# A change to a kernel

A Trainium2 kernel in Tile. Each change is traced through the code before it is run; then its result is given, and at the end why.

## The inputs

From the reference program:

~~~python
D_MODEL = 1024
BATCH = 1
SEQ = 512
DEPTH = 1
GRID_W = 64
CTX_LEN = 256
CONV_WIDTH = D_MODEL // 2
RET_HEADS = 4
RET_HEAD_DIM = (D_MODEL - CONV_WIDTH) // RET_HEADS
RET_WIDTH = RET_HEADS * RET_HEAD_DIM
MIX_WIDTH = CONV_WIDTH + RET_WIDTH
RET_CHUNK = 128
ROPE_BASE = 10000.0
N_EXPERTS = 16
EC_CAPACITY_FACTOR = 2
D_EXPERT = 2 * D_MODEL
RMS_EPS = 1e-6
GN_EPS = 1e-6
SPLITS = (CONV_WIDTH, CONV_WIDTH, CONV_WIDTH, RET_WIDTH, RET_WIDTH, RET_WIDTH, RET_WIDTH)
IN_COLS = sum(SPLITS)
SPLIT_IDX = tuple(int(s) for s in np.cumsum(SPLITS)[:-1])
kernel_name = "hybrid_conv_retention_ec_moe_dit"
_drawn_inputs = setup_inputs
def setup_inputs(seed: int = 0) -> dict:
    key = jax.random.key(seed)
    ks = jax.random.split(key, 22)
    f32 = jnp.float32
    def nrm(k, shape, scale):
        return jax.random.normal(k, shape, f32) * scale
    decay_base = jnp.log(2.0 ** (5.0 + jnp.arange(RET_HEADS, dtype=f32)) - 1.0)
    return {
        "x": nrm(ks[0], (BATCH, SEQ, D_MODEL), 1.0),
        "c": nrm(ks[1], (BATCH, D_MODEL), 1.0),
        "ctx": nrm(ks[2], (BATCH, CTX_LEN, D_MODEL), 1.0),
        "c_ctx": nrm(ks[3], (D_MODEL,), 1.0),
        "w_ada": nrm(ks[4], (DEPTH, D_MODEL, 6 * D_MODEL), 0.5 * D_MODEL ** -0.5),
        "b_ada": nrm(ks[5], (DEPTH, 6 * D_MODEL), 0.02),
        "pre_mix_g": 1.0 + nrm(ks[6], (DEPTH, D_MODEL), 0.05),
        "post_mix_g": 1.0 + nrm(ks[7], (DEPTH, D_MODEL), 0.05),
        "pre_ffn_g": 1.0 + nrm(ks[8], (DEPTH, D_MODEL), 0.05),
        "post_ffn_g": 1.0 + nrm(ks[9], (DEPTH, D_MODEL), 0.05),
        "w_in": nrm(ks[10], (DEPTH, D_MODEL, IN_COLS), D_MODEL ** -0.5),
        "conv_w": nrm(ks[11], (DEPTH, 3, CONV_WIDTH), 3.0 ** -0.5),
        "conv_b": nrm(ks[12], (DEPTH, CONV_WIDTH), 0.02),
        "ret_decay_logit": decay_base[None, None, :] + nrm(ks[13], (DEPTH, 2, RET_HEADS), 0.1),
        "ret_norm_g": 1.0 + nrm(ks[14], (DEPTH, RET_WIDTH), 0.05),
        "w_out": nrm(ks[15], (DEPTH, MIX_WIDTH, D_MODEL), MIX_WIDTH ** -0.5),
        "w_router": nrm(ks[16], (DEPTH, D_MODEL, N_EXPERTS), D_MODEL ** -0.5),
        "b_router": nrm(ks[17], (DEPTH, N_EXPERTS), 0.01),
        "w_gate": nrm(ks[18], (DEPTH, N_EXPERTS, D_MODEL, D_EXPERT), D_MODEL ** -0.5),
        "w_up": nrm(ks[19], (DEPTH, N_EXPERTS, D_MODEL, D_EXPERT), D_MODEL ** -0.5),
        "w_down": nrm(ks[20], (DEPTH, N_EXPERTS, D_EXPERT, D_MODEL), D_EXPERT ** -0.5),
    }
def setup_inputs(seed=0):
    import zlib
    import numpy as np
    out = dict(_drawn_inputs(seed))
    spreads = {}
    factors = {'post_ffn_g': 3.822, 'conv_b': 3.106, 'b_router': 3.761}
    for name, (base, spread) in spreads.items():
        noise = np.random.default_rng([zlib.crc32(name.encode()), seed]).standard_normal(out[name].shape)
        drawn = base * np.exp(spread * noise) if base else spread * noise
        out[name] = __import__('jax').numpy.asarray(drawn.astype(out[name].dtype))
    for name, factor in factors.items():
        out[name] = (out[name] * factor).astype(out[name].dtype)
    return out
~~~

## The kernel

This version passes the check below. Parts that the changes do not touch are left out, as marked.

~~~python
from collections import deque
from contextlib import ExitStack
import numpy as np
import concourse.bass as bass
import concourse.tile as tile
from concourse import mybir
from concourse._compat import with_exitstack
F32 = mybir.dt.float32
F32R = mybir.dt.float32r
I32 = mybir.dt.int32
AF = mybir.ActivationFunctionType
ALU = mybir.AluOpType
AX = mybir.AxisListType
PSUM = bass.MemoryType.PSUM
D = 1024
N = 512
NB = N // 128
M = 256
MB = M // 128
KC = D // 128
H = 4
HD = 128
E = 16
CAP = 64
F = 2048
GW = 64
# ... lines 27 to 30 left out
for _n, _w in (("c", 8), ("cc", 8), ("b_ada", 48), ("pre_mix", 8), ("post_mix", 8), ("pre_ffn", 8),
               ("post_ffn", 8), ("conv_w", 12), ("conv_b", 4), ("ret_g", 4), ("lam", 8), ("b_r", 16),
               ("w_r", 128), ("ident", 128), ("slot", 64), ("sel", 16)):
# ... lines 34 to 36 left out
def block_kernel(ctx: ExitStack, tc: tile.TileContext, sm_d, crow_d, rope_d, x_d, ctx_d, ada_d, adat_d, wh_d, wc_d, wo_d,
                 wg_d, wu_d, wd_d, out_d):
    nc = tc.nc
    PE, ACT, DVE, POOL, SP = nc.tensor, nc.scalar, nc.vector, nc.gpsimd, nc.sync
    ctx.enter_context(tc.manual_schedule())
    mm = PE.matmul
    MUL, ADD, SUB = ALU.mult, ALU.add, ALU.subtract
    const = ctx.enter_context(tc.tile_pool(name="const", bufs=1))
    arena = ctx.enter_context(tc.tile_pool(name="arena", bufs=1))
    mix_sb, mix_ps = ExitStack(), ExitStack()
    tmpp = mix_sb.enter_context(tc.tile_pool(name="mixtmp", bufs=1))
    pp = mix_ps.enter_context(tc.tile_pool(name="mixps", bufs=1, space=PSUM))
    def slot(i, shape, dtype=F32, name=None):
        return arena.tile(shape, dtype, tag=f"slot{i}", name=name or f"slot{i}")
    free = deque()
# ... lines 52 to 65 stand in the diff
                pump()
    class Direct:
        def __init__(self, out, src):
            self.out, self.src = out, src
        def load(self):
            SP.dma_start(out=self.out, in_=self.src)
    def pump():
        while pending and (free or isinstance(pending[0], Direct)):
            pending.popleft().load()
    def queue(shape, srcs):
        p = Piece(shape, srcs)
        pending.append(p)
        return p
    ada = {}
    whead = [[None, None] for _ in range(H)]
    wconv = [[None, None] for _ in range(H)]
    def q_ada(i):
        ada[i] = [queue([128, 4, 512], [(None, ada_d[i, :, 4 * h:4 * h + 4])]) for h in range(2)]
    def q_head(g, hs=(0, 1)):
        for h in hs:
            whead[g][h] = queue([128, 4, 512], [(None, wh_d[g, :, 4 * h:4 * h + 4])])
    def q_conv(g, hs=(0, 1)):
        for h in hs:
            wconv[g][h] = queue([128, 4, 384], [(None, wc_d[g, :, 4 * h:4 * h + 4])])
    sm = const.tile([128, _NCOL], F32, name="sm")
    rope = tmpp.tile([128, 6, 192], F32, name="rope")
    crow = tmpp.tile([128, D], F32, name="crow")
    xs0 = [slot(11, [128, 2, D], name="x01"), slot(12, [128, 2, D], name="x23")]
    cxt = slot(13, [128, 2, D], name="ctxraw")
# ... lines 95 to 105 left out
    for b in range(MB):
        pending.append(Direct(cxt[:, b], ctx_d[b * 128:(b + 1) * 128]))
    pending.append(Direct(rope, rope_d))
    pending.append(Direct(crow, crow_d))
    def q_order(names):
        for nm in names.split():
            kind, g, h = nm[0], int(nm[1:-1]), "ab".index(nm[-1])
            if kind == "a":
# ... lines 114 to 120 stand in the diff
            for j in range(4)]
    wgate, wup, wdown = [], [], []
    for e in range(E):
        wgate.append([queue([128, F], [(None, wg_d[e, 128 * k:128 * k + 128])]) for k in range(8)])
        wup.append([queue([128, F], [(None, wu_d[e, 128 * k:128 * k + 128])]) for k in range(8)])
        if e < E - 1:
            wdown.append([queue([128, 2, D], [(None, wd_d[e, 256 * k:256 * k + 256].rearrange("(c p) d -> p c d", c=2))])
                          for k in range(8)])
        else:
            def src(r, n, k):
                return wd_d[e, r:r + 128 * n, 512 * (k // 4):512 * (k // 4) + 512].rearrange("(c p) d -> p c d", c=n)
            wdown.append([queue([128, 4, 512], [(None, src(512 * (k % 4), 4, k))]) for k in range(7)])
            wdown[e].append(queue([128, 4, 512], [(slice(c, c + 1), src(1536 + 128 * c, 1, 7)) for c in range(4)]))
    free.extend([6, 7, 8, 9, 10, 14])
    pump()
    def col(name):
        a, b = _COLS[name]
        return sm[:, a:b]
    ident = col("ident")
    wr = col("w_r").rearrange("p (k e) -> p k e", k=KC)
    def bank(shape=(128, 512)):
        return pp.tile(list(shape), F32, tag="m", name="m", bufs=3)
    hcount = [0]
    def hbank(i=None, shape=(128, 512)):
        if i is None:
            i = hcount[0] % 4
            hcount[0] += 1
        return pp.tile(list(shape), F32, tag=f"h{i}", name=f"h{i}")
    mhalf = const.tile([128, 8], F32, name="mhalf")
    DVE.memset(mhalf, -0.5)
    def rsqrt(out, ms, eps, ms2=None):
        if ms2 is None:
            DVE.tensor_scalar(out, ms, eps, None, op0=ADD)
        else:
            DVE.tensor_scalar(out, ms, ms2, eps, op0=ADD, op1=ADD)
        POOL.tensor_tensor(out, out, mhalf[:, :out.shape[1]], op=ALU.pow)
    crep = const.tile([128, KC, 32], F32, name="crep")
    for s, nm in ((0, "c"), (1, "cc")):
        ACT.activation(crep[:, :, 16 * s:16 * s + 16], col(nm).unsqueeze(2).to_broadcast([128, KC, 16]), AF.Silu)
    b1 = const.tile([128, 8], F32, name="b1")
    DVE.tensor_scalar(b1, col("b_ada")[:, 8:16], 1.0, None, op0=ADD)
# ... lines 162 to 164 left out
    def decay_logs():
        lt = tmpp.tile([128, 4, 8], F32, tag="yn", name="lt")
        DVE.scalar_tensor_tensor(lt[:, 0], col("lam"), -1.0, col("lam"), op0=MUL, op1=ALU.max)
        ACT.activation(lt[:, 1], lt[:, 0], AF.Exp, scale=-1.0)
        DVE.tensor_scalar(lt[:, 2], lt[:, 1], 2.0, None, op0=ADD)
# ... lines 170 to 172 left out
        DVE.tensor_scalar(lt[:, 3], lt[:, 2], 2.0 / 17.0, 2.0 / 15.0, op0=MUL, op1=ADD)
        for n in (13, 11, 9, 7, 5, 3, 1):
            DVE.tensor_tensor(lt[:, 3], lt[:, 3], lt[:, 2], MUL)
            DVE.tensor_scalar(lt[:, 3], lt[:, 3], 2.0 / n, None, op0=ADD)
        DVE.tensor_tensor(lt[:, 3], lt[:, 3], lt[:, 1], MUL)
        DVE.tensor_scalar(lt[:, 0], col("lam"), -1.0, 0.0, op0=MUL, op1=ALU.max)
        DVE.tensor_tensor(lgn, lt[:, 0], lt[:, 3], ADD)
# ... lines 180 to 196 stand in the diff
        n = len(blocks)
        junk = tmpp.tile([128, D], F32, tag="rtmp", name="junk")
        for b, t in enumerate(blocks):
            ACT.activation(junk, t, AF.Square, scale=1.0 / 32.0, accum_out=msx[:, c0 + b:c0 + b + 1])
        rsqrt(rsx[:, c0:c0 + n], msx[:, c0:c0 + n], 1e-6)
        for b, t in enumerate(blocks):
            DVE.tensor_scalar(t, t, rsx[:, c0 + b:c0 + b + 1], None, op0=MUL)
    sc1 = const.tile([128, KC, 2], F32, name="sc1")
    sh1 = const.tile([128, KC, 2], F32, name="sh1")
    def small_bank():
        return pp.tile([128, 512], F32, tag="hc", name="sb")
    def ada_slice(i):
        ps = small_bank()
        for k in range(KC):
            w = ada[i][k // 4].t[:, k % 4]
            for j in range(4):
                mm(ps[32 * j:32 * j + 32, 0:128], crep[:, k], w[:, 128 * j:128 * j + 128],
                   start=(k == 0), stop=(k == KC - 1), tile_position=(0, 32 * j), skip_group_check=True)
            if k % 4 == 3:
                ada[i][k // 4].done()
        sb = tmpp.tile([128, 128], F32, tag="yn", name="adasb")
        ACT.copy(sb, ps[:, 0:128])
        yield
        PE.transpose(ps[:, 128:256], sb, ident)
# ... lines 221 to 224 left out
        DVE.tensor_tensor(sc1[:, k], v[:, 2:4], bc(b1), ADD)
        DVE.tensor_tensor(sh1[:, k], v[:, 0:2], bc(col("b_ada")), ADD)
        DVE.tensor_tensor(sc1[:, k], sc1[:, k], bc(col("pre_mix")), MUL)
        yield
        los = []
        for k in (2 * i, 2 * i + 1):
            ps = small_bank() if i else bank()
            for b in range(NB):
                PE.transpose(ps[:, 128 * b:128 * b + 128], xs0[b // 2][:, b % 2, 128 * k:128 * k + 128], ident)
            t = tmpp.tile([128, N], F32, tag=("cu", "cy")[k % 2], name="t")
            los.append(split_mod(t, ps, hxh[k // 4][:, k % 4], hxl[k // 4][:, k % 4], k, 0))
            if i:
                los.pop()()
                yield
        if los:
# ... lines 240 to 257 stand in the diff
    hxl = [slot(i, [128, 4, N], F32R, name="hxl") for i in (2, 3)]
    hch = slot(4, [128, KC, M], F32R, name="hch")
    hcl = slot(5, [128, KC, M], F32R, name="hcl")
    def split_mod(t, ps, hi, lo, k, s):
        DVE.tensor_scalar(t, ps, sc1[:, k, s:s + 1], sh1[:, k, s:s + 1], op0=MUL, op1=ADD)
        ACT.activation(hi, ps, AF.Identity, scale=sc1[:, k, s:s + 1], bias=sh1[:, k, s:s + 1])
        return lambda: DVE.tensor_tensor(lo, t, hi.bitcast(F32), SUB)
    def c_chunks(i, ps):
        for j, k in enumerate((2 * i, 2 * i + 1)):
            for b in range(MB):
                PE.transpose(ps[:, 256 * j + 128 * b:256 * j + 128 * b + 128], cxt[:, b, 128 * k:128 * k + 128], ident)
        t = tmpp.tile([128, 2, M], F32, tag=("rtmp", "yn")[i % 2], name="t")
        s = [split_mod(t[:, j], ps[:, 256 * j:256 * j + 256], hch[:, 2 * i + j], hcl[:, 2 * i + j], 2 * i + j, 1)
             for j in range(2)]
        return lambda: [lo() for lo in s]
    wseq = [(whead[1], 512), (wconv[1], 384), (whead[2], 512), (wconv[2], 384),
            (whead[3], 512), (wconv[3], 384)]
    wseq = [(g, k, 0, width) for g, width in wseq for k in range(KC)]
    c0s, h0s = [[(g, k, 0, w) for k in range(KC)] for g, w in ((wconv[0], 384), (whead[0], 512))]
    wseq = ([w for k in (0, 2, 4, 6) for s in (c0s, h0s) for w in s[k:k + 2]]
            + [(whead[0], k, 128, 256) for k in range(KC)] + wseq)
    wdone = deque()
    ahead = [1]
    def w_fill():
        while wseq and len(wdone) < ahead[0] and wseq[0][0][wseq[0][1] // 4].t is not None:
            g, k, at, width = wseq.pop(0)
            raw = g[k // 4].t[:, k % 4, at:at + width]
            hi = tmpp.tile([128, 512], F32R, tag="whi", name="whi", bufs=3)[:, :width]
            lo = tmpp.tile([128, 512], F32R, tag="wlo", name="wlo", bufs=3)[:, :width]
            ACT.copy(hi, raw)
            POOL.tensor_tensor(lo, raw, hi.bitcast(F32), SUB)
            if k % 4 == 3 and not (g is whead[0] and at == 0):
                g[k // 4].done()
            wdone.append((hi, lo))
    def w_next():
        w_fill()
        return wdone.popleft()
    head_data = {}
    def ctx_mm(pc, k, hi, lo):
        ch, cl = hch[:, k], hcl[:, k]
        for b in range(MB):
            s = slice(128 * b, 128 * b + 128)
            mm(pc[:, b], ch[:, s], hi, start=(k == 0 and b == 0), stop=False, skip_group_check=True)
            mm(pc[:, b], cl[:, s], hi, start=False, stop=False, skip_group_check=True)
            mm(pc[:, b], ch[:, s], lo, start=False, stop=(k == KC - 1 and b == 1), skip_group_check=True)
    def head_steps(g, first=(0, 1, 2, 3), later_ctx=False):
        ph = [hbank(b) for b in range(NB)]
        if not later_ctx:
            pc = pp.tile([128, MB, 256], F32, tag="hc", name="pc")
        for k in range(KC):
            hi, lo = w_next()
            xh, xl = hxh[k // 4][:, k % 4], hxl[k // 4][:, k % 4]
            for b in (first if k == 0 else range(NB)):
                s = slice(128 * b, 128 * b + 128)
                mm(ph[b], xh[:, s], hi, start=(k == 0), stop=False)
                mm(ph[b], xl[:, s], hi, start=False, stop=False)
                mm(ph[b], xh[:, s], lo, start=False, stop=(k == KC - 1))
            if not later_ctx:
                ctx_mm(pc, k, hi[:, 128:384], lo[:, 128:384])
            if k < KC - 1 or later_ctx:
                yield
        if later_ctx:
            pc = pp.tile([128, MB, 256], F32, tag="hc", name="pc")
            for k in range(KC):
                ctx_mm(pc, k, *w_next())
        qkv = tmpp.tile([128, NB, 384], F32, tag="qkv", name="qkv")
        gate = tmpp.tile([128, NB, 128], F32, tag="gate", name="gate", bufs=2)
        kv = tmpp.tile([128, MB, 256], F32, tag="kv", name="kv")
        rt = tmpp.tile([128, NB, 2, 128], F32, tag="rtmp", name="rt")
        v = [tmpp.tile([128, 6, 128], F32R, tag=f"v{s}", name="v") for s in range(2)]
        for b in range(NB):
            ACT.copy(qkv[:, b], ph[b][:, 0:384])
            ACT.activation(gate[:, b], ph[b][:, 384:512], AF.Silu)
        ACT.copy(kv, pc)
# ... lines 332 to 339 left out
        DVE.tensor_tensor(qk, qk, rt.rearrange("p b z e -> p b (z e)"), ADD)
        ACT.copy(v[0][:, 2:6], qkv[:, :, 256:384])
# ... lines 342 to 344 left out
        DVE.tensor_tensor(k4, k4, cos[:, 0:2].unsqueeze(2).to_broadcast([128, 2, 2, 64]), MUL)
        DVE.tensor_tensor(k4, k4, r4, ADD)
        ACT.copy(v[0][:, 0:2], kv[:, :, 128:256])
        DVE.tensor_tensor(v[1][:, 2:6], qkv[:, :, 256:384], v[0][:, 2:6].bitcast(F32), SUB)
        DVE.tensor_tensor(v[1][:, 0:2], kv[:, :, 128:256], v[0][:, 0:2].bitcast(F32), SUB)
        head_data[g] = (qkv, gate, kv, v)
        yield
# ... lines 352 to 362 stand in the diff
        for b in range(NB):
            PE.transpose(ps[:, 128 * b:128 * b + 128], qkv[:, b, 0:128], ident)
        ACT.copy(qt[0], ps)
        DVE.tensor_tensor(qt[1], ps, qt[0].bitcast(F32), SUB)
        yield
        for lo, n, src in ((2, NB, lambda b: qkv[:, b, 128:256]), (0, MB, lambda b: kv[:, b, 0:128])):
            ps = bank([128, n, 128])
            for b in range(n):
                PE.transpose(ps[:, b], src(b), ident)
            ACT.mul(kt[0][:, lo:lo + n], ps, KSCALE)
            DVE.scalar_tensor_tensor(kt[1][:, lo:lo + n], ps, KSCALE, kt[0][:, lo:lo + n].bitcast(F32), op0=MUL, op1=SUB)
        yield
        sc = {}
        py = None
        def scores(j):
            ps = bank()
            mm(ps, kt[0][:, j], qt[0], start=True, stop=False)
            mm(ps, kt[0][:, j], qt[1], start=False, stop=False)
            mm(ps, kt[1][:, j], qt[0], start=False, stop=True)
            hi = tmpp.tile([128, N], F32R, tag="shi", name="shi", bufs=2)
            lo = tmpp.tile([128, N], F32R, tag="slo", name="slo", bufs=2)
            t = tmpp.tile([128, N], F32, tag="sf", name="sf")
            d = dc[:, 128 - 128 * j:640 - 128 * j] if j < 2 else dl[:, 384 - 128 * (j - 2):896 - 128 * (j - 2)]
            DVE.tensor_tensor(t, ps, d, MUL)
            ACT.copy(hi, t)
            DVE.tensor_tensor(lo, t, hi.bitcast(F32), SUB)
            sc[j] = hi, lo
        def values(j, start, stop):
            hi, lo = sc[j]
            mm(py, v[0][:, j], hi, start=start, stop=False)
            mm(py, v[1][:, j], hi, start=False, stop=False)
            mm(py, v[0][:, j], lo, start=False, stop=stop)
        order = [2, 3, 4, 5, 0, 1]
        for i in range(8):
            if i < 6:
                scores(order[i])
            if i >= 2:
# ... lines 400 to 410 stand in the diff
            PE.transpose(ps[:, b], yt[:, 128 * b:128 * b + 128], ident)
        st = tmpp.tile([128, NB, 6], F32, tag="bst", name="bst")
        mv = tmpp.tile([128, NB, 2], F32, tag="bmv", name="bmv")
        rs = tmpp.tile([128, NB], F32, tag="brs", name="brs")
        for b in range(NB):
            DVE.bn_stats(st[:, b], ps[:, b])
# ... lines 417 to 424 stand in the diff
        DVE.tensor_tensor(yn, yn, gate, MUL)
        if h < H - 1:
            ACT.activation(warm, mhalf[:, 0:1], AF.Silu)
        yield
        yield
        ps = bank()
        for b in range(NB):
            PE.transpose(ps[:, 128 * b:128 * b + 128], yn[:, b], ident)
        g = col("ret_g")[:, h:h + 1]
        t = tmpp.tile([128, N], F32, tag="yt", name="rt32")
        ACT.mul(mixt["r"][0][:, h], ps, g)
        DVE.tensor_scalar(t, ps, g, None, op0=MUL)
        split_out(t, mixt["r"], h)
        yield
    def conv_steps(g, between=None):
        ps = [bank() if g == 0 else hbank(t) for t in range(3)]
        for k in range(KC):
            hi, lo = w_next()
            xh, xl = hxh[k // 4][:, k % 4], hxl[k // 4][:, k % 4]
            for t in range(3):
                s = slice(128 * t, 128 * t + 128)
                mm(ps[t], hi[:, s], xh, start=(k == 0), stop=False)
                mm(ps[t], hi[:, s], xl, start=False, stop=False)
                mm(ps[t], lo[:, s], xh, start=False, stop=(k == KC - 1))
            if k < KC - 1:
# ... lines 450 to 476 stand in the diff
    for _ in range(6):
        mm(ps, zero[:, 0:128], zero, start=True, stop=True)
    decay_logs()
    row_norm([xs0[b // 2][:, b % 2] for b in range(NB)], 0)
    c0, h0 = conv_steps(0), head_steps(0, later_ctx=True)
    for _ in ada_slice(0):
        pass
# ... lines 484 to 496 stand in the diff
            next(ar)
    mixt["c"] = (slot(11, [128, H, N], F32R, name="chi"), slot(12, [128, H, N], F32R, name="clo"))
    next(c0)
    lo0 = c_chunks(0, small_bank())
# ... lines 501 to 515 stand in the diff
    held.update((13, 14))
# ... lines 517 to 542 stand in the diff
    wo = [(slot(a, [128, 2, D], F32R, name="wohi"), slot(b, [128, 2, D], F32R, name="wolo")) for a, b in ((4, 5),)]
    def wo_slots(a, b):
        wo.append((slot(a, [128, 2, D], F32R, name="wohi"), slot(b, [128, 2, D], F32R, name="wolo")))
    def wo_split(j, s, eng):
        t = wout[j].t[:, s]
        ACT.copy(wo[j][0][:, s], t)
        eng.tensor_tensor(wo[j][1][:, s], t, wo[j][0][:, s].bitcast(F32), SUB)
        if s == 1:
            wout[j].done()
    def wo_mm(dst, b, i, hf):
        row = wo_rows[i]
        src = mixt["c"] if row < 4 else mixt["r"]
        s = slice(128 * b, 128 * b + 128)
        ah, al = src[0][:, row % 4, s], src[1][:, row % 4, s]
        c = slice(512 * hf, 512 * hf + 512)
        wh, wl = wo[i // 2][0][:, i % 2, c], wo[i // 2][1][:, i % 2, c]
        mm(dst, ah, wh, start=(i == 0), stop=False)
        mm(dst, ah, wl, start=False, stop=False)
        mm(dst, al, wh, start=False, stop=(i == 7))
    v1 = const.tile([128, KC], F32, name="v1")
    v2 = const.tile([128, KC], F32, name="v2")
    s2 = const.tile([128, KC], F32, name="s2")
    rb = const.tile([128, E], F32, name="rb")
    vbc = const.tile([128, D], F32, tag="vbc", name="vbc")
    sh2 = mods[:, 1]
    def router_bias():
        ps = bank()
        for k in range(KC):
            mm(ps[:, 0:E], sh2[:, k:k + 1].to_broadcast([128, 128]), wr[:, k], start=(k == 0), stop=(k == KC - 1))
        DVE.tensor_tensor(rb, ps[:, 0:E], col("b_r"), ADD)
    def gate_rows_1():
        for hf in range(2):
            ps = bank()
            for k in range(4):
                mm(ps[:, 128 * k:128 * k + 128], v1[:, 4 * hf + k:4 * hf + k + 1].to_broadcast([128, 128]), ident,
                   start=True, stop=True)
            ACT.copy(vbc[:, 512 * hf:512 * hf + 512], ps)
    last = r
    r = retention(3)
    for i, _ in enumerate(conv_steps(3)):
        if i == 1:
            for _ in last:
# ... lines 585 to 621 stand in the diff
    moe = ctx.enter_context(tc.tile_pool(name="moe", bufs=1, reuse_waits="tile"))
    xp = moe.tile([128, NB, D], F32, name="xp")
    for b in range(NB):
        SP.dma_start(out=xp[:, b], in_=x_d[128 * b:128 * b + 128])
    for i in ("a0", "a1", "zx", "b0", "b1"):
        moe_slots[i] = lambda shape, i=i: moe.tile(shape, F32, tag=i, name=i)
    held.clear()
    held.update(("a0", "a1", "zx"))
    free.extend(["b0", "b1", "a0", "a1", "zx"])
    pump()
    wr2 = moe.tile([128, KC, 32], F32, tag="pg", name="wr2")
    POOL.memset(wr2, 0.0)
    DVE.tensor_tensor(wr2[:, :, 0:E], wr, s2.unsqueeze(2).to_broadcast([128, KC, E]), MUL)
    ms = const.tile([128, NB, 4], F32, name="ms")
    rs1 = const.tile([128, NB], F32, name="rs1")
    rs2 = const.tile([128, NB], F32, name="rs2")
    aff = const.tile([128, NB, E], F32, name="aff")
    rows = moe.tile([E, 2, N], F32, tag="pt", name="rows")
    affT, work = rows[:, 0], rows[:, 1]
# ... lines 641 to 690 stand in the diff
        for j, b in enumerate(bs):
            PE.transpose(ps[0:E, 128 * j:128 * j + 128], aff[:, b], ident)
        ACT.copy(affT[:, 128 * bs[0]:128 * bs[-1] + 128], ps[0:E, 0:128 * len(bs)])
    def chain(*gens):
        for g in gens:
            yield from g
    for b in range(2):
        for hf in range(2):
            post_half(b, hf)
        post(b)
    pm[2] = [bank(), bank()]
    pm[3] = [bank(), pp.tile([128, 512], F32, tag="hc", name="pm3")]
    def both(a, b):
        for _ in a:
            yield
            next(b)
# ... lines 707 to 735 stand in the diff
        for hf in range(2):
            ps = hbank()
            for k in range(4):
                mm(ps[:, 128 * k:128 * k + 128], v2[:, 4 * hf + k:4 * hf + k + 1].to_broadcast([128, 128]), ident,
# ... lines 740 to 746 stand in the diff
    one16 = moe.tile([E, N], F32, tag="eq", name="one16")
    POOL.memset(one16, 1.0)
    gate_rows()
    for i in range(CAP // 8):
        DVE.max(out=mx, in_=cur)
        DVE.match_replace(out=work, in_to_replace=mx, in_values=cur, imm_value=-1.0)
        cur = work
    msk = moe.tile([E, N], F32, tag="ht", name="msk")
    DVE.tensor_scalar(msk, work, 0.0, None, op0=ALU.is_lt)
    DVE.tensor_tensor_scan(work, one16, msk, 0.0, MUL, ADD)
    idx = const.tile([128, NB, E], F32, name="idx")
    rsm = const.tile([128, NB, E], F32, name="rsm")
    for src, dst in ((msk, rsm), (work, idx)):
        ps = hbank(shape=(128, NB, E))
# ... lines 761 to 766 stand in the diff
    mp = ctx.enter_context(tc.tile_pool(name="moeps", bufs=1, space=PSUM, reuse_waits="tile"))
    def mbank(shape=(128, 512)):
        return mp.tile(list(shape), F32, tag="b", name="b", bufs=8)
    iota = col("slot")
    LAST = E // 2 - 1
    zx = []
    def z_and_xs():
        t = moe.tile([128, 2, 1024], F32, tag="zx", name="zx")
        zx.extend((t[:, 0].rearrange("p (a c) -> p a c", a=2), t[:, 1].rearrange("p (a c) -> p a c", a=KC)))
    class Pair:
        def __init__(self, p):
            self.p = p
            self.gathered = set()
            e = 2 * p
            self.eq = moe.tile([128, NB, 2, CAP], F32, tag="eq", name="eq")
            self.pg = moe.tile([128, NB, 4, CAP], F32, tag="pg", name="pg")
# ... lines 783 to 789 stand in the diff
                    c = e + o
                    POOL.tensor_scalar(self.pg[:, b, at], iota, idx[:, b, c:c + 1], aff[:, b, c:c + 1],
                                       op0=ALU.is_equal, op1=MUL)
            if p % 2:
                if not zx:
                    z_and_xs()
                self.xs = zx[1]
            else:
                self.xs = moe.tile([128, KC, 128], F32, tag="xs", name="xs")
        def gather(self, kk):
            n = 1 if self.p == 0 else 4
            if kk % n == 0:
                self.ps = mbank()
            self.gathered.add(kk)
            i = self.ps[:, 128 * (kk % 4):128 * (kk % 4) + 128]
            for b in range(NB):
                mm(i, xp[:, b, 128 * kk:128 * kk + 128], self.eq[:, b].rearrange("p a c -> p (a c)"),
                   start=(b == 0), stop=(b == NB - 1))
            if kk % n == n - 1:
                for k in range(kk - n + 1, kk + 1):
                    o, i = self.xs[:, k], self.ps[:, 128 * (k % 4):128 * (k % 4) + 128]
                    if k % 2:
                        ACT.activation(o, i, AF.Identity, scale=s2[:, k:k + 1], bias=sh2[:, k:k + 1])
                    else:
                        DVE.tensor_scalar(o, i, s2[:, k:k + 1], sh2[:, k:k + 1], op0=MUL, op1=ADD)
        def back(self):
            self.pt = moe.tile([128, 2, N], F32, tag="pt", name="pt")
            for o in range(2):
                ps = mbank()
                a = 2 * o if self.p == LAST else o
                for b in range(NB):
                    PE.transpose(ps[:, 128 * b:128 * b + 128], self.pg[:, b, a:a + 2].rearrange("p a c -> p (a c)"), ident)
                ACT.copy(self.pt[:, o], ps)
    acc = []
    def add(b, hf, ps):
        a = acc[b // 2][:, b % 2, hs[hf]]
        DVE.tensor_tensor(a, a, ps, ADD)
    def combine(pr, z):
        if pr.p == 0:
            acc.extend(moe.tile([128, 2, D], F32, tag=f"a{i}", name="acc") for i in range(2))
        for b in range(NB):
            for hf in range(2):
                ps = mbank()
                mm(ps, pr.pt[:, hf, 128 * b:128 * b + 128], z[:, hf], start=True, stop=True)
                if pr.p == 0:
                    DVE.tensor_copy(acc[b // 2][:, b % 2, hs[hf]], ps)
                else:
                    add(b, hf, ps)
    def single(pr, z):
        for b in range(NB):
            for hf in range(2):
                ps = mbank()
                q = slice(64 * hf, 64 * hf + 64)
                mm(ps, pr.pt[q, 0, 128 * b:128 * b + 128], z[q, 0], start=True, stop=True, tile_position=(64 * hf, 0))
                add(b, hf, ps)
    def expert(e, pr, nxt):
        odd = e % 2
        ws = (wgate[e], wup[e])
        gu = [[mbank(), mbank()] for _ in ws]
# ... lines 849 to 852 left out
        for n, (m, k) in enumerate(order):
            if e == 0:
                want = [q[1] for q in order[:n + 2]]
                for kk in want:
                    if kk not in pr.gathered:
                        pr.gather(kk)
            w = ws[m][k]
            for i in range(2):
                for hf in range(2):
                    mm(gu[m][i][64 * hf:64 * hf + 64], pr.xs[:, k, 64 * odd:64 * odd + 64],
                       w.t[:, 512 * (2 * i + hf):512 * (2 * i + hf) + 512], start=(k == left[m][0]), stop=(k == left[m][-1]),
                       tile_position=(0, 64 * hf), skip_group_check=True)
            w.done()
            if nxt is not None and m:
                nxt.gather(k)
        hv = moe.tile([128, 2, 512], F32, tag="hv", name="hv")
        ht = moe.tile([128, 8, 128], F32, tag="ht", name="ht")
        for i in range(2):
            ACT.activation(hv[:, i], gu[0][i], AF.Silu)
            DVE.tensor_tensor(hv[:, i], hv[:, i], gu[1][i], MUL)
        if not odd:
            pr.back()
        for i in range(2):
            ps = mbank()
            for j in range(4):
                PE.transpose(ps[:, 128 * j:128 * j + 128], hv[:, i, 128 * j:128 * j + 128], ident)
            if i:
                ACT.copy(ht[:, 4:8].rearrange("p a c -> p (a c)"), ps)
            else:
                DVE.tensor_copy(ht[:, 0:4].rearrange("p a c -> p (a c)"), ps)
        def lhs(fc):
            nb, j = fc // 4, fc % 4
            return ht[:, (nb // 2) * 4 + j, 64 * (nb % 2):64 * (nb % 2) + 64]
        return lhs
    def down(e, lhs, z, swap):
        ps = mbank()
        for k in range(8):
            for c in range(2):
                fc = 2 * k + c
                for hf in range(2):
                    dh = hf ^ swap
                    mm(ps[64 * hf:64 * hf + 64], lhs(fc), wdown[e][k].t[:, c, 512 * dh:512 * dh + 512],
# ... lines 895 to 898 left out
        ps = mbank()
# ... lines 900 to 938 left out
    def first_half():
        bk = [mbank(), mbank()]
        for b in range(NB):
# ... lines 942 to 944 left out
            sq = moe.tile([128, 512], F32, tag="eq", name="sq")
# ... lines 946 to 949 left out
    ps = down_last(E - 1, lhs, 0, {(k, 3): sm_it for k in range(4)})
# ... lines 951 to 953 left out
    ps = down_last(E - 1, lhs, 1, {(0, 3): fh, (1, 1): fh, (1, 3): fh, (2, 1): fh})
# ... lines 955 to 965 left out
    for b in range(NB):
        last_back(pq[b], b, False)
        sq = moe.tile([128, 512], F32, tag="eq", name="sq")
        ACT.activation(sq, pq[b], AF.Square, scale=1.0 / 32.0, accum_out=ms[:, b, 1:2])
# ... lines 970 to 976 left out
def _layout(a):
# ... lines 978 to 999 left out
    cb, cc, cx, q, k, v, g = [wi[:, 512 * i:512 * i + 512] for i in range(7)]
# ... lines 1001 to 1021 left out
    for i, (shape, dtype) in enumerate(_OUTS):
# ... lines 1023 to 1030 left out
~~~

## The check

Each version is built for the chip and then run in the instruction-level simulator with its race detector on. The run must end, and the outputs must be finite and agree with the reference within bounds. A version can fail by a data race, a semaphore race, a deadlock, NaN or inf, wrong values, a read of memory that it has not written, or a refusal by the build. The simulator fills memory that was never written with NaN and refuses most reads of bytes that still belong to an earlier tile. Tile gives a tile its slot at its first write; tiles of one tag take their slots in the order in which the code first writes them, while other ready work may be reordered; a deadlock over slots is found when the kernel is built.

## Change 1, to the kernel above

~~~diff
--- before.py
+++ after.py
@@ -52,14 +52,18 @@
     pending = deque()
     held = set()
     moe_slots = {}
+    queued = [0.0]
+    clock = [0.0]
     class Piece:
         def __init__(self, shape, srcs):
-            self.shape, self.srcs, self.t, self.i = shape, srcs, None, None
+            self.shape, self.srcs, self.t, self.i, self.ready = shape, srcs, None, None, 1e9
         def load(self):
             self.i = i = free.popleft()
             self.t = moe_slots[i](self.shape) if i in moe_slots else slot(i, self.shape)
             for sel, src in self.srcs:
                 SP.dma_start(out=self.t if sel is None else self.t[:, sel], in_=src)
+            queued[0] = max(queued[0], clock[0]) + 2.9
+            self.ready = queued[0] + 3.0
         def done(self):
             if self.i not in held:
                 free.append(self.i)
@@ -114,7 +118,7 @@
                 ada.setdefault(g, [None, None])[h] = queue([128, 2, D], [(None, adat_d[g - 4, :, 2 * h:2 * h + 2])])
             else:
                 (q_head if kind == "h" else q_conv)(g, (h,))
-    q_order("h1a a4a a4b h1b a5a a5b c1a a6a c1b a6b a7a h2a a7b h2b a8a a8b c2a a9a c2b a9b h3a a10a a10b h3b a11a a11b "
+    q_order("h1a a4a a4b h1b a5a a5b c1a a6a c1b a6b h2a a7a h2b a7b a8a a8b c2a a9a c2b h3a a9b a10a h3b a10b a11a a11b "
             "c3a c3b")
     wo_rows = [4, 5, 6, 0, 1, 2, 3, 7]
     wout = [queue([128, 2, D], [(s, wo_d[128 * wo_rows[2 * j + s]:128 * wo_rows[2 * j + s] + 128]) for s in range(2)])
@@ -180,17 +184,23 @@
         DVE.tensor_scalar(lg, lgn, -1.0, None, op0=MUL)
         DVE.tensor_scalar(lgo[:, 0:4], lg[:, 0:4], 512.0, None, op0=MUL)
         DVE.tensor_scalar(lgo[:, 4:8], lg[:, 4:8], 256.0, None, op0=MUL)
+    tables = {}
     def decay_tables(h):
         dl = tmpp.tile([128, 896], F32, tag="dl", name="dl")
         dc = tmpp.tile([128, 640], F32, tag="dc", name="dc")
         rel = tmpp.tile([128, 896], F32, tag="rtmp", name="rel")
+        tables[h] = dl, dc
         POOL.iota(rel, [[1, 896]], base=-384, channel_multiplier=-1, allow_small_or_imprecise_dtypes=True)
+        yield
         DVE.tensor_scalar(dl, rel, lg[:, h:h + 1], None, op0=MUL)
         DVE.scalar_tensor_tensor(dl, rel, lgn[:, 4 + h:5 + h], dl, op0=MUL, op1=ALU.min)
+        yield
         ACT.activation(dc, rel[:, :640], AF.Exp, scale=lg[:, h:h + 1], bias=lgo[:, h:h + 1])
         ACT.activation(rel[:, :640], rel[:, :640], AF.Exp, scale=lgn[:, 4 + h:5 + h], bias=lgo[:, 4 + h:5 + h])
         ACT.activation(dl, dl, AF.Exp)
-        return (dl, dc), lambda: POOL.tensor_tensor(dc, dc, rel[:, :640], ADD)
+        yield
+        POOL.tensor_tensor(dc, dc, rel[:, :640], ADD)
+        yield
     msx = const.tile([128, 8], F32, name="msx")
     rsx = const.tile([128, 8], F32, name="rsx")
     def row_norm(blocks, c0):
@@ -240,18 +250,20 @@
             w_fill()
         for lo in los:
             lo()
+    ar_next = []
     mods = const.tile([128, 4, KC], F32, name="mods")
     def ada_rest():
         ACT.activation(crow, crow, AF.Silu)
-        yield
         for i in range(4, 12):
             s, k = (i - 4) // 2, 4 * (i % 2)
             for j in range(4):
+                ar_next[:] = [ada[i][j // 2]]
+                yield
                 w = ada[i][j // 2].t[:, j % 2]
                 DVE.scalar_tensor_tensor(w, w, 1.0, crow, op0=MUL, op1=MUL, accum_out=mods[:, s, k + j:k + j + 1])
                 if j % 2:
                     ada[i][j // 2].done()
-                yield
+        ar_next.clear()
         m = mods.rearrange("p s k -> p (s k)")
         DVE.tensor_tensor(m, m, col("b_ada")[:, 16:48], ADD)
     hxh = [slot(i, [128, 4, N], F32R, name="hxh") for i in (0, 1)]
@@ -352,11 +364,11 @@
     mixt = {}
     def split_out(t, dst, g):
         DVE.tensor_tensor(dst[1][:, g], t, dst[0][:, g].bitcast(F32), SUB)
-    tables = {}
     warm = mhalf[:, 7:8]
     def retention(h):
         qkv, gate, kv, v = head_data[h]
         dl, dc = tables[h]
+        tab = decay_tables(h + 1) if h < H - 1 else iter((0, 0, 0, 0))
         qt = [tmpp.tile([128, N], F32R, tag=f"qt{s}", name="qt") for s in range(2)]
         kt = [tmpp.tile([128, 6, 128], F32R, tag=f"kt{s}", name="kt") for s in range(2)]
         ps = bank()
@@ -400,11 +412,12 @@
                 if py is None:
                     py = bank()
                 values(order[i - 2], i == 2, i == 7)
+            if i in (4, 6):
+                next(tab)
             yield
         yt = tmpp.tile([128, N], F32, tag="yt", name="yt")
         ACT.copy(yt, py)
-        if h < H - 1:
-            tables[h + 1], dc_sum = decay_tables(h + 1)
+        next(tab)
         yield
         ps = bank([128, NB, 128])
         for b in range(NB):
@@ -417,8 +430,7 @@
         for b in range(NB):
             DVE.bn_aggr(mv[:, b], st[:, b])
         rsqrt(rs, mv[:, :, 1], 1e-6)
-        if h < H - 1:
-            dc_sum()
+        next(tab)
         yn = tmpp.tile([128, NB, 128], F32, tag="yn", name="yn")
         for b in range(NB):
             DVE.tensor_scalar(yn[:, b], ps[:, b], mv[:, b, 0:1], rs[:, b:b + 1], op0=SUB, op1=MUL)
@@ -450,27 +462,33 @@
                 yield
         u = tmpp.tile([128, N], F32, tag="cu", name="cu")
         y = tmpp.tile([128, N], F32, tag="cy", name="cy")
-        cb = tmpp.tile([128, N], F32, tag="yt", name="cb")
+        cb = tmpp.tile([128, N], F32, tag="cb", name="cb")
         ACT.copy(u, ps[0])
         ACT.copy(y, ps[1])
         ACT.copy(cb, ps[2])
+        cw = col("conv_w")
+        def product():
+            DVE.tensor_tensor(u, u, y, MUL)
+        def taps():
+            ACT.activation(y, u, AF.Identity, scale=cw[:, 4 + g:5 + g], bias=col("conv_b")[:, g:g + 1])
+            ur, yr = u.rearrange("p (r w) -> p r w", w=GW), y.rearrange("p (r w) -> p r w", w=GW)
+            DVE.scalar_tensor_tensor(yr[:, :, 1:], ur[:, :, :-1], cw[:, g:g + 1], yr[:, :, 1:], op0=MUL, op1=ADD)
+            DVE.scalar_tensor_tensor(yr[:, :, :-1], ur[:, :, 1:], cw[:, 8 + g:9 + g], yr[:, :, :-1], op0=MUL, op1=ADD)
+            DVE.tensor_tensor(y, y, cb, MUL)
+        def split():
+            ACT.copy(mixt["c"][0][:, g], y)
+            split_out(y, mixt["c"], g)
         if g == 0:
             yield
-        DVE.tensor_tensor(u, u, y, MUL)
-        cw = col("conv_w")
-        ACT.activation(y, u, AF.Identity, scale=cw[:, 4 + g:5 + g], bias=col("conv_b")[:, g:g + 1])
-        ur, yr = u.rearrange("p (r w) -> p r w", w=GW), y.rearrange("p (r w) -> p r w", w=GW)
-        DVE.scalar_tensor_tensor(yr[:, :, 1:], ur[:, :, :-1], cw[:, g:g + 1], yr[:, :, 1:], op0=MUL, op1=ADD)
-        DVE.scalar_tensor_tensor(yr[:, :, :-1], ur[:, :, 1:], cw[:, 8 + g:9 + g], yr[:, :, :-1], op0=MUL, op1=ADD)
-        DVE.tensor_tensor(y, y, cb, MUL)
-        ACT.copy(mixt["c"][0][:, g], y)
-        split_out(y, mixt["c"], g)
-        yield
-    def drive(main, *sides):
-        for _ in main:
-            for side, n in sides:
-                for _ in range(n):
-                    next(side, None)
+        later.extend((product, taps, split))
+        yield
+    later = deque()
+    def step(us):
+        clock[0] += us
+        if later:
+            later.popleft()()
+        elif ar_next and ar_next[0].ready <= clock[0]:
+            next(ar, None)
     zero = tmpp.tile([128, 512], F32, tag="yt", name="zero")
     DVE.memset(zero, 0.0)
     ps = small_bank()
@@ -484,13 +502,14 @@
     ahead[0] = 3
     w_fill()
     for i in range(1, 4):
+        clock[0] = 14.0 * i
         sl = ada_slice(i)
         for g in (c0, c0, h0, h0):
             next(g)
             next(sl)
         if i == 1:
-            tables[0], dc_sum = decay_tables(0)
-            dc_sum()
+            for _ in decay_tables(0):
+                pass
         if i == 2:
             row_norm([cxt[:, b] for b in range(MB)], 4)
             ar = ada_rest()
@@ -501,15 +520,15 @@
     next(c0)
     lo0()
     lo1 = c_chunks(1, small_bank())
-    next(ar)
+    step(2.5)
     next(h0)
     lo1()
     lo2 = c_chunks(2, bank())
-    next(ar)
+    step(2.5)
     next(h0)
     lo2()
     c_chunks(3, bank())()
-    next(ar)
+    step(2.5)
     if 14 in free:
         free.remove(14)
         free.append(14)
@@ -517,26 +536,22 @@
     free.append(13)
     pump()
     next(h0)
-    next(ar)
-    ar_head = ((1, 1, 1, 1, 1, 1, 1, 1), (1, 1, 1, 1, 1, 1, 0, 0), (1, 1, 1, 1, 0, 0, 0, 0))
-    ar_conv = (1, 1, 1, 1, 1, 0, 0, 0)
+    step(2.5)
     r = retention(0)
     for h in range(3):
         for i, _ in enumerate(head_steps(h + 1, (3, 0, 1, 2) if h else (0, 1, 2, 3))):
-            for _ in range(2 if i < 6 else 0):
+            for _ in range((1, 1, 2, 2, 2, 2, 2, 0)[i]):
                 next(r)
-            if h == 0 and i == 3:
+            if h == 0 and i == 2:
                 next(c0)
-            for _ in range(ar_head[h][i]):
-                next(ar, None)
+            step(3.2)
         if h == 0:
             mixt["r"] = (slot(13, [128, H, N], F32R, name="rhi"), slot(14, [128, H, N], F32R, name="rlo"))
         if h < 2:
             for i, _ in enumerate(conv_steps(h + 1)):
                 if i >= 1:
                     next(r, None)
-                for _ in range(ar_conv[i]):
-                    next(ar, None)
+                step(2.6)
             r = retention(h + 1)
     held.clear()
     held.update((9, 10))
@@ -585,37 +600,39 @@
                 pass
         if i >= 1:
             next(r)
-        if 2 <= i <= 5:
+        if 3 <= i <= 6:
             next(r)
-        if i == 6:
+        if i == 2:
             for _ in ar:
                 pass
+        if i == 4:
             router_bias()
-        if i == 2:
-            wo_split(0, 0, POOL)
+        step(2.6)
+        if i in (2, 3):
+            wo_split(0, i - 2, POOL)
         if i == 4:
-            wo_split(0, 1, POOL)
-    for a, b in ((0, 1), (2, 3), (9, 10)):
+            wo_slots(0, 2)
+        if i in (5, 6):
+            wo_split(1, i - 5, DVE)
+    for a, b in ((1, 3), (9, 10)):
         wo_slots(a, b)
-    wo_split(1, 0, DVE)
     po = [hbank(i) for i in range(4)]
     for i in range(8):
         for b, hf in ((1, 1), (0, 0), (0, 1), (1, 0)):
             wo_mm(po[2 * b + hf], b, i, hf)
-        if i != 3:
+        if i in (0, 2, 4):
             next(r, None)
-        if i == 0:
-            DVE.tensor_tensor(v1, mods[:, 0], col("post_mix"), MUL)
-        if i == 0:
-            wo_split(1, 1, DVE)
         if i in (0, 2):
             for s in range(2):
                 wo_split(i // 2 + 2, s, POOL)
+        step(2.6)
+        if i == 0:
+            DVE.tensor_tensor(v1, mods[:, 0], col("post_mix"), MUL)
         if i == 4:
             gate_rows_1()
             DVE.tensor_tensor(v2, mods[:, 3], col("post_ffn"), MUL)
             DVE.scalar_tensor_tensor(s2, mods[:, 2], 1.0, col("pre_ffn"), op0=ADD, op1=MUL)
-        if i == 6:
+        if i == 5:
             for _ in r:
                 pass
     mix_sb.close()
@@ -641,50 +658,64 @@
     hs = [slice(0, 512), slice(512, 1024)]
     mvt = {}
     pm = {0: po[0:2], 1: po[2:4]}
+    def square(src, out):
+        sq = moe.tile([128, 512], F32, tag="eq", name="sq")
+        ACT.activation(sq, src, AF.Square, scale=1.0 / 32.0, accum_out=out)
     def post_half(b, hf):
         if hf == 0:
             mvt[b] = moe.tile([128, D], F32, tag="ht", name="mv")
         p = pm[b][hf]
-        sq = moe.tile([128, 512], F32, tag="eq", name="sq")
-        ACT.activation(sq, p, AF.Square, scale=1.0 / 32.0, accum_out=ms[:, b, hf:hf + 1])
+        square(p, ms[:, b, hf:hf + 1])
         DVE.tensor_tensor(mvt[b][:, hs[hf]], p, vbc[:, hs[hf]], MUL)
     def post(b):
         rsqrt(rs1[:, b:b + 1], ms[:, b, 0:1], 1e-6, ms[:, b, 1:2])
+        post_sum(b)
+    def post_sum(b):
         for hf in range(2):
             x = xp[:, b, hs[hf]]
             DVE.scalar_tensor_tensor(x, mvt[b][:, hs[hf]], rs1[:, b:b + 1], x, op0=MUL, op1=ADD)
-            sq = moe.tile([128, 512], F32, tag="eq", name="sq")
-            ACT.activation(sq, x, AF.Square, scale=1.0 / 32.0, accum_out=ms[:, b, 2 + hf:3 + hf])
+            square(x, ms[:, b, 2 + hf:3 + hf])
         rsqrt(rs2[:, b:b + 1], ms[:, b, 2:3], 1e-6, ms[:, b, 3:4])
-    def route(b):
-        xt = moe.tile([128, KC, 128], F32, tag="hv", name="xt")
+    def turned(src, tag, eng):
+        xt = moe.tile([128, KC, 128], F32, tag=tag, name="xt")
         for hf in range(2):
             ps = hbank(shape=(128, 4, 128))
             for k in range(4):
                 kk = 4 * hf + k
-                PE.transpose(ps[:, k], xp[:, b, 128 * kk:128 * kk + 128], ident)
-            if hf:
-                ACT.copy(xt[:, 4:8], ps)
+                PE.transpose(ps[:, k], src[:, 128 * kk:128 * kk + 128], ident)
+            if eng[hf] is ACT:
+                ACT.copy(xt[:, 4 * hf:4 * hf + 4], ps)
             else:
-                DVE.tensor_copy(xt[:, 0:4], ps)
-        yield
+                DVE.tensor_copy(xt[:, 4 * hf:4 * hf + 4], ps)
+        return xt
+    def logits(xt):
         ps = hbank()
         for r in range(2):
             for g in range(4):
                 k = 4 * r + g
                 mm(ps[32 * g:32 * g + 32, 0:128], wr2[:, k], xt[:, k], start=(r == 0), stop=(r == 1),
                    tile_position=(0, 32 * g), skip_group_check=True)
-        lp = moe.tile([128, 128], F32, tag="lp", name="lp")
+        lp = moe.tile([128, 128], F32, tag="lp", name="lp", bufs=2)
         ACT.copy(lp, ps[:, 0:128])
         yield
-        mm(ps[:, 128:128 + E], lp, col("sel"), start=True, stop=True, skip_group_check=True)
+        o = ps[:, 128:128 + E]
+        mm(o, lp, col("sel"), start=True, stop=True, skip_group_check=True)
+        yield o
+    def softmax(b, o):
         lo = moe.tile([128, E], F32, tag="lo", name="lo", bufs=2)
         st = moe.tile([128, 4], F32, tag="st", name="st", bufs=2)
-        DVE.scalar_tensor_tensor(lo, ps[:, 128:128 + E], rs2[:, b:b + 1], rb, op0=MUL, op1=ADD)
+        DVE.scalar_tensor_tensor(lo, o, rs2[:, b:b + 1], rb, op0=MUL, op1=ADD)
         DVE.tensor_reduce(st[:, 0:1], lo, axis=AX.X, op=ALU.max, negate=True)
         ACT.activation(lo, lo, AF.Exp, bias=st[:, 0:1], accum_out=st[:, 1:2])
         DVE.reciprocal(st[:, 2:3], st[:, 1:2])
         DVE.tensor_scalar(aff[:, b], lo, st[:, 2:3], None, op0=MUL)
+    def route(b):
+        xt = turned(xp[:, b], "hv", (DVE, ACT))
+        yield
+        g = logits(xt)
+        next(g)
+        yield
+        softmax(b, next(g))
         yield
     def to_rows(bs):
         ps = hbank()
@@ -707,29 +738,42 @@
             yield
     rt01 = both(route(0), route(1))
     n = 0
-    for b, rows in ((2, (0, 1)), (3, (0, 1)), (2, range(2, 8)), (3, range(2, 8))):
-        for i in rows:
+    for b, part in ((2, (0, 1)), (3, (0, 1)), (2, range(2, 8)), (3, range(2, 8))):
+        for i in part:
             for hf in range(2):
                 wo_mm(pm[b][hf], b, i, hf)
                 n += 1
-                if n >= 8 and n % 2 == 0:
+                if n % 2 == 0 and (8 <= n <= 20 or n == 30):
                     next(rt01, None)
-                if i == 7:
+                if i == 7 and b == 2:
                     post_half(b, hf)
             if b == 3 and i % 2 == 1:
-                free.extend([(4, 5), (0, 1), (2, 3), (9, 10)][i // 2])
+                free.extend([(4, 5), (0, 2), (1, 3), (9, 10)][i // 2])
                 pump()
         if b == 2 and i == 7:
             post(2)
             rt01 = chain(rt01, route(2))
     free.extend([11, 12, 13, 14])
     pump()
-    post(3)
+    mvt[3] = moe.tile([128, D], F32, tag="ht", name="mv")
+    for h in range(2):
+        DVE.tensor_tensor(mvt[3][:, hs[h]], pm[3][h], vbc[:, hs[h]], MUL)
+        square(pm[3][1 - h], ms[:, 3, 1 - h:2 - h])
+    rsqrt(rs1[:, 3:4], ms[:, 3, 0:1], 1e-6, ms[:, 3, 1:2])
+    next(rt01)
+    xa = turned(xp[:, 3], "xs", (DVE, ACT))
+    xb = turned(mvt[3], "hv", (ACT, ACT))
+    post_sum(3)
+    ga, gb = logits(xb), logits(xa)
+    for _ in range(2):
+        ob, oa = next(ga), next(gb)
     for _ in rt01:
         pass
     to_rows((0, 1, 2))
-    for _ in route(3):
-        pass
+    la = moe.tile([128, E], F32, name="la")
+    DVE.tensor_copy(la, oa)
+    DVE.scalar_tensor_tensor(la, ob, rs1[:, 3:4], la, op0=MUL, op1=ADD)
+    softmax(3, la)
     to_rows((3,))
     v2b = const.tile([128, D], F32, tag="vbc", name="vbc")
     def gate_rows():
@@ -740,7 +784,7 @@
                    start=True, stop=True)
             ACT.copy(v2b[:, 512 * hf:512 * hf + 512], ps)
         ps = hbank()
-        for _ in range(13):
+        for _ in range(12):
             mm(ps, ident, v2b[:, 0:512], start=True, stop=True)
     mx = moe.tile([E, 8], F32, name="mx")
     cur = affT
@@ -761,6 +805,9 @@
         for b in range(NB):
             PE.transpose(ps[:, b], src[:, 128 * b:128 * b + 128], ident[0:E, 0:E])
         DVE.tensor_copy(dst, ps)
+    ps = hbank()
+    for _ in range(2):
+        mm(ps, ident, v2b[:, 0:512], start=True, stop=True)
     POOL.tensor_tensor(aff, aff, rsm, MUL)
     DVE.tensor_tensor(rsm, rsm, rs2.unsqueeze(2).to_broadcast([128, NB, E]), MUL)
     mix_ps.close()
@@ -783,7 +830,7 @@
             for b in range(NB):
                 for o in range(2):
                     c = e + o
-                    DVE.tensor_scalar(self.eq[:, b, o], iota, idx[:, b, c:c + 1], rsm[:, b, c:c + 1], op0=ALU.is_equal, op1=MUL)
+                    (POOL if p == 0 and b == 3 else DVE).tensor_scalar(self.eq[:, b, o], iota, idx[:, b, c:c + 1], rsm[:, b, c:c + 1], op0=ALU.is_equal, op1=MUL)
             order = ((0, 0), (1, 1), (2, 0)) if p < LAST else ((0, 0), (1, 0), (2, 1), (3, 1))
             for b in range(NB):
                 for at, o in order:
~~~

### Trace

1. Hunks in order.
- `Piece` gains `ready`; `queued` and `clock` hold Python floats. `q_order` reorders ring pieces.
- `decay_tables` becomes a generator over tags `dl`, `dc`, `rtmp`, stepped by `next(tab)` in `retention`.
- `ada_rest` publishes `ar_next`. Conv tails go into `later`; `cb` gets its own tag.
- `step` replaces the fixed side schedules. Output-weight slots become (4,5), (0,2), (1,3), (9,10).
- `route` is split into `turned`, `logits` and `softmax`, and `lp` gets `bufs=2`. Block 3 uses `turned(xp[:, 3], "xs")` and `turned(mvt[3], "hv")`.
- Dummy matmul counts change, and one `eq` build moves to POOL.

2. Can `rel` (tag `rtmp`, one buffer) still be live when `rt` is written? `retention` yields after `qt`, after `kt`, eight times in the loop, after `yt` (11th) and after `yn` (12th). `(1, 1, 2, 2, 2, 2, 2, 0)` sums to 12 before the tail of `head_steps` runs. `next(tab)` occurs at i=4, at i=6, after `yt` and after `rsqrt`: four calls for four yields. The 12th step issues `POOL.tensor_tensor(dc, dc, rel[:, :640], ADD)`, before `rt`. The new `dl` is first written at i=6, after the last `scores` at i=5. `iter((0, 0, 0, 0))` covers h=3.

3. `later`: conv 0 extends it at head i=2, and `step` runs `product`, `taps`, `split` at i=2, 3, 4. Conv 1 and 2 run `product` at i=7 and the other two in the next head. Conv 3 finishes `split` at output row i=1, and channel group 3 is read at i=6 (`wo_rows[6]` = 3). Each `u`, `y`, `cb` is consumed before its tag is rewritten.

4. Are ring pieces loaded when used? `ready` is 1e9 until `load`, so `step` never touches an unloaded ada piece. The initial queue lines are left out. Assuming the usual twelve pieces there, h1a is the 13th load and w3 the 44th. After 13 and 14 drop out, five slots rotate. Even with all 38 pieces through a11b done, loads reach only 17 + 28 - 2 = 43. So when `held.update((9, 10))` runs, slots 9 and 10 can hold no piece beyond w2. `wo_split(3, ...)` first writes slots 9 and 10 at i=2, after w2 is split at i=0. On that count no cycle arises here.

5. Slots 0 and 2 hold `hxh[0]` and `hxl[0]`, last read at k=3 of conv 3. `wo_slots(0, 2)` comes at i=4 and the first write at i=5. Slots 1 and 3 are rewritten after the whole conv. `for _ in ar` at i=2 precedes `router_bias()` at i=4, so `mods` is complete. `retention(3)` gets 7 + 4 steps, then 3 more, before row 7 reads it.

6. Position of `rt01`. `route` has three yields, and `both` yields twice per trip, so six in all. Values of n: b=2 rows 0,1 give 1 to 4; b=3 rows 0,1 give 5 to 8; b=2 rows 2 to 7 give 9 to 20; the last block gives 21 to 32. The condition fires at n = 8, 10, 12, 14, 16, 18, 20: six yields, and the seventh call exhausts the generator. After n=20, `chain(rt01, route(2))` is bound. At n=30, route(2) runs its first part, `turned(xp[:, 2], "hv")`. The bare `next(rt01)` after `rsqrt(rs1[:, 3:4]...)` runs its second part: `g = logits(xt)`, `next(g)`, which takes `ps = hbank()`, issues eight matmuls, copies to `lp` and stops. The last matmul into that tile, `mm(o, lp, col("sel"), ...)`, and the DVE read of `o` come only at `for _ in rt01`.

7. Does `lp` with two buffers lock? Route 2's `lp` stays live, A takes the other buffer, and B's ACT copy waits. PE next issues the `sel` matmul of A, which needs only A's finished copy. That releases A's buffer, and B can take it before its own `sel` matmul. With slots taken from whatever is free, this one closes.

8. Are there enough `h` banks? `hbank()` without an index uses `hcount[0] % 4`, and each tag `h{i}` has one buffer. Let route 2's `logits` take count c. `xa = turned(...)` calls `hbank` twice: c+1, c+2. `xb = turned(mvt[3], "hv", ...)` calls it twice: c+3, c+4. Since c+4 ≡ c modulo 4, the second half of `xb` asks for the bank of route 2's unfinished `ps`. No other `hbank()` lies between them; `post_sum` follows `xb` and takes none.

9. Following it on PE: the four transposes of `xb`, hf=1, are the first writes of the new tile and need the old tile released. The old tile's remaining accesses are `mm(ps[:, 128:128 + E], lp, ...)` on PE and the DVE `scalar_tensor_tensor` on `o`. Both are traced after `xb`, after both block-3 `logits` and after `ob, oa`. The whole body is under `tc.manual_schedule()`, so the written order is taken as PE's order. The Trainium skill's TensorE page says matmuls start and complete in program order; only LDWEIGHTS is pulled ahead. The transpose waits for a release that needs a later PE instruction: a cycle.

10. Could the passing version have had the same shape? There `turned` of routes 0 and 1 took counts 0 to 3 (relative) and `logits` 4 and 5; route 2's turn took 6 and 7 and its `logits` 8. Nothing took four more banks before route 2 finished, since `route(3)` ran after `for _ in rt01`. Only the new block-3 path inserts four.

11. Remaining places. `mvt[3]` takes tag `ht` after `post(2)` has read `mvt[2]`. `xb` takes `hv` after route 2's logits matmuls. Linearity holds: `oa` from `xp`, plus `rs1` times `ob` from `mvt[3]`, both before `post_sum`'s update reaches the transposed copies. `square(pm[3][1 - h], ...)` fills both columns. The POOL `tensor_scalar` reads SBUF only.

12. The ring, `rtmp` and `lp` suspicions close on their counts. The wrap of four `hbank()` calls onto route 2's open logits bank does not close. It depends on no timing, only on PE keeping its written order, so it should be met when slots are assigned. What remains in doubt is whether the builder might lift the ready `sel` matmul ahead. The forecast is a deadlock over the `h` bank.

Verdict before the run: it deadlocks (chance of passing: 27 in 100).

### Result

The version deadlocked.

~~~text
DeadlockException: Deadlock detected!
Tile h0_2996 (needed by I-2997, InstMatmult from kernel.py::685) is waiting for a slot of tag 'h0' (without tag= or offset=, a tile's tag is its name) of pool 'mixps' (bufs=1); all of that tag's slots are held by h0_2965.
Tile slot7_3174 (needed by I-3175, InstDMACopy from kernel.py::64) is waiting for a slot of tag 'slot7' (without tag= or offset=, a tile's tag is its name) of pool 'arena' (bufs=1); all of that tag's slots are held by slot7_2377.
If the tiles on a line above must be live at the same time, raise bufs= for their tag or give some of them another tag.
  line 1073, in kernel: with _tile.TileContext(nc) as tc:
~~~

## Trying a fix

Steps 8 and 9 found this: h0_2965 is route 2's open logits bank, h0_2996 the bank for the second half of `xb`, whose transpose is I-2997. Likely slot7_2377 merely awaits later PE work. The repair tried here traces route 2's last bank read before `xb`.

~~~diff
--- before.py
+++ after.py
@@ -763,4 +763,5 @@
     next(rt01)
     xa = turned(xp[:, 3], "xs", (DVE, ACT))
+    next(rt01)
     xb = turned(mvt[3], "hv", (ACT, ACT))
     post_sum(3)
~~~

The added step runs the `sel` matmul and `softmax` of route 2, so the h0 bank is released before the fourth following `hbank()` call wants it. Block 3's logits then take h1 and h2, and `to_rows((0, 1, 2))` takes h3, with no further wrap onto an open bank. Its `lp` buffer is also free before block 3 needs two. The slot7 line may hide a separate ring fault, and the reordered router has not yet been checked for values; both weigh less than the closed cycle. Chance of passing: 83 in 100.

The patched version passed the check.

The run confirms that the patched version passes, values included; it was not run on a chip. The `slot7` line is gone too, which fits the reading offered as likely. The patch cures the fault for the check. It changes the written order: `xb`'s transposes no longer stand between route 2's `lp` copy and its `sel` matmul. By the same count, moving the existing `for _ in rt01:` loop above `xb` would also do; that was not run. The try asked for route 2's last bank read before `xb`, which is stricter than needed: with these banks it is enough that it is written before the first transpose of `xb`'s second half.

## Why change 1 failed

`hbank()` without an index takes `hcount[0] % 4`, with one buffer per tag, so the fourth call after an open bank needs its release. Under `tc.manual_schedule()` PE keeps the written order, so the bank's last access by PE (here the `sel` matmul) has to be written before PE's first write of the tile that this call returns. The rule comes from the code and the message. The kernel before the change met it: no `hbank()` call lay between route 2's logits bank and its `sel` matmul.

On a chip. The build stops while the instructions are being ordered, so no program exists and nothing reaches a chip.

The trace in hindsight. The forecast was right and by the true cause. Steps 8 and 9 decided it, and both hold; route 2's logits bank is count 8 and the bank of `xb`'s second half is count 12, and both give the `h0` of the message. Step 1 is inexact on one point that changes nothing: the `eq` line moves two builds to POOL, one for each `o` of block 3 in pair 0. Step 4 rested on left-out queue lines and an assumed twelve pieces. Step 7 assumed that a third `lp` may take whichever buffer is free; the patched version finishes with route 2's `lp` before block 3 takes its two, so its run does not test that. Step 12's doubt, whether the builder would lift the ready `sel` matmul ahead, is settled: it did not.

To carry over. When a change leaves a generator paused while it holds a tile from a round-robin allocator with one buffer per tag, count the allocator calls up to the line that resumes it past the tile's last access. If the count reaches the number of tags under a manual schedule, and the tile that wraps is first written before that line, it waits on a release written behind it.
